# A change to a kernel

A Trainium2 kernel in Tile for eight cores. Each change is traced through the code before it is run; then its result is given, and at the end why.

## The inputs

From the reference program:

~~~python
D_MODEL = 1024
BATCH = 1
SEQ = 256
DEPTH = 1
DEC_BATCH = 1
DEC_SEQ = 2048
PAST_LEN = 128
D_MIX = D_MODEL
N_MIXERS = 4
D_BRANCH = D_MIX // N_MIXERS
N_GROUPS = 4
D_GROUP = D_BRANCH // N_GROUPS
POOL_WINDOWS = (2, 4, 8, 16)
CHUNK = 128
GRID_W = 64
NA_KH_MAX = 8
NA_KW = 16
N_IN_SLICES = 11
D_IN = N_IN_SLICES * D_BRANCH
RMS_EPS = 1e-6
LN_EPS = 1e-5
kernel_name = "hybrid_parallel_group_encoder"
_first_inputs = setup_float32
_narrow_inputs = setup_float32
_drawn_inputs = setup_float32
def setup_float32(seed: int = 0) -> dict:
    key = jax.random.key(0)
    ks = jax.random.split(key, 17)
    f32 = jnp.float32
    n = lambda k, s: jax.random.normal(k, s, f32)
    return {
        "x_prompt": n(ks[0], (BATCH, SEQ, D_MODEL)),
        "x_sample": n(ks[1], (DEC_BATCH, DEC_SEQ, D_MODEL)),
        "c_prompt": n(ks[2], (BATCH, D_MODEL)),
        "c_sample": n(ks[3], (DEC_BATCH, D_MODEL)),
        "norm_g": 1.0 + 0.02 * n(ks[4], (DEPTH, D_MODEL)),
        "w_ada": n(ks[5], (DEPTH, D_MODEL, 3 * D_MODEL)) * (0.5 * D_MODEL ** -0.5),
        "b_ada": 0.02 * n(ks[6], (DEPTH, 3 * D_MODEL)),
        "w_in": n(ks[7], (DEPTH, D_MODEL, D_IN)) * D_MODEL ** -0.5,
        "w_out": n(ks[8], (DEPTH, D_MIX, D_MODEL)) * D_MIX ** -0.5,
        "pool_w": n(ks[9], (DEPTH, N_GROUPS, D_GROUP, D_GROUP)) * D_GROUP ** -0.5,
        "pool_scale": 1.0 + 0.02 * n(ks[10], (DEPTH, D_BRANCH)),
        "sgu_norm_g": 1.0 + 0.02 * n(ks[11], (DEPTH, D_BRANCH)),
        "sgu_w": n(ks[12], (DEPTH, N_GROUPS, CHUNK, CHUNK)) * CHUNK ** -0.5,
        "sgu_b": 1.0 + 0.02 * n(ks[13], (DEPTH, N_GROUPS, CHUNK)),
        "fnet_w": n(ks[14], (DEPTH, N_GROUPS, D_GROUP, D_GROUP)) * D_GROUP ** -0.5,
        "na_rpb": 0.1 * n(ks[15], (DEPTH, N_GROUPS, 2 * NA_KH_MAX - 1, 2 * NA_KW - 1)),
        "final_norm_g": 1.0 + 0.02 * n(ks[16], (D_MODEL,)),
    }
def setup_float32(seed=0):
    import zlib
    import numpy as np
    out = dict(_first_inputs(seed))
    spreads = {}
    factors = {'norm_g': 8.0,
     'b_ada': 4.513,
     'pool_scale': 8.0,
     'sgu_norm_g': 8.0,
     'sgu_b': 8.0,
     'na_rpb': 8.0,
     'final_norm_g': 2.864}
    for name, (base, spread) in spreads.items():
        noise = np.random.default_rng([zlib.crc32(name.encode()), seed]).standard_normal(out[name].shape)
        drawn = base * np.exp(spread * noise) if base else spread * noise
        out[name] = __import__('jax').numpy.asarray(drawn.astype(out[name].dtype))
    for name, factor in factors.items():
        out[name] = (out[name] * factor).astype(out[name].dtype)
    return out
def setup_float32(seed=0):
    out = dict(_narrow_inputs(seed))
    wider = {'pool_scale': 4.62,
     'sgu_norm_g': 6.08,
     'sgu_b': 6.27,
     'na_rpb': 7.51,
     'final_norm_g': 3.37}
    for name, times in wider.items():
        mean = out[name].mean()
        out[name] = (mean + times * (out[name] - mean)).astype(out[name].dtype)
    return out
def setup_float32(seed=0):
    import zlib
    import numpy as np
    out = dict(_drawn_inputs(seed))
    spreads = {}
    factors = {}
    for name, (base, spread) in spreads.items():
        noise = np.random.default_rng([zlib.crc32(name.encode()), seed]).standard_normal(out[name].shape)
        drawn = base * np.exp(spread * noise) if base else spread * noise
        out[name] = __import__('jax').numpy.asarray(drawn.astype(out[name].dtype))
    for name, factor in factors.items():
        out[name] = (out[name] * factor).astype(out[name].dtype)
    return out
def setup_inputs():
    return {k: jnp.asarray(v).astype(jnp.bfloat16) for k, v in setup_float32(0).items()}
~~~

## The kernel

This version passes the check below. Parts that the changes do not touch are left out, as marked.

~~~python
import numpy as np
import ml_dtypes
from concourse import mybir
import concourse.bass as bass
from concourse.libnrt import PhysicalAddress, get_dma_mask_from_physical, logical_to_physical_core_id
BF = mybir.dt.bfloat16
F32 = mybir.dt.float32
AF = mybir.ActivationFunctionType
ALU = mybir.AluOpType
AX = ("core_a", "core_b", "hbm")
G8 = [list(range(8))]
NEG = -1.0e30
# ... lines 13 to 16 left out
def _tables():
# ... lines 18 to 23 left out
    ct = np.zeros((8, 128, 8, 2, 256))
# ... lines 25 to 30 left out
    pt = np.zeros((8, 128, 2, 2, 32))
# ... lines 32 to 58 left out
    for half in range(2):
        cc = 32 * half + 31 - np.arange(32)
# ... lines 61 to 64 left out
        cm[:, half] = np.tile(mm[:, (0 if half == 0 else 24):(40 if half == 0 else 64)], (4, 1))
# ... lines 66 to 73 left out
def kernel(tc, ins, outs):
    nc = tc.nc
    T = {k: nc.inline_tensor(v, name="tab_" + k) for k, v in _tables().items()}
    pid = nc.partition_id()
    POOLE = [mybir.EngineType.Pool]
    def popc(m):
        return bin(m).count("1")
    def phys(arm, rank):
        base = arm.logical - arm.logical % 8
        return PhysicalAddress.from_phys(
            logical_to_physical_core_id(base + rank, arm.pa.node_id, trn_type="TRN2"), arm.pa.node_id)
    def send(cc, arm, d, dst, src, sem, local=None):
        t = phys(arm, d)
        m = get_dma_mask_from_physical(arm.pa.phys, t.phys)
        cc.remote_dma(dst, src, remote_sem=sem, pid=t.pnc, routing_id=t.rid, dma_engine_mask=m, local_sem=local)
        return popc(m)
# ... lines 90 to 94 left out
    es = contextlib.ExitStack()
    with es:
        es.enter_context(tc.manual_schedule())
        sb = es.enter_context(tc.sbuf_pool(name="sb", bufs=1))
        wk = es.enter_context(tc.sbuf_pool(name="wk", bufs=2))
        ps = es.enter_context(tc.psum_pool(name="ps", bufs=8))
        def S(name, shape, dt=BF):
            return sb.tile(shape, dt, name=name)
        def P(shape, dt=F32, name="pb"):
            return ps.tile(shape, dt, name=name, tag="bank")
        xe = S("xe", [128, 2, 8, 256])
        wada = xe[:].rearrange("p a b c -> p (a b c)")[:, 0:3072].rearrange("p (k c) -> p k c", k=8)
        cvec = S("cvec", [128, 2, 8])
        xt = S("xt", [128, 3, 1024])
        bada = S("bada", [1, 384])
        wsrc = ins["w_ada"][0].rearrange("(p k) c -> p k c", k=8)
        nc.scalar.dma_start(out=cvec[:, 0, :], in_=ins["c_sample"][0].rearrange("(p k) -> p k", k=8))
# ... lines 112 to 136 stand in the diff
        zz = S("zz", [1, 128])
        nc.vector.memset(zz[:], 0.0)
        nc.gpsimd.dma_start(out=scr[0:1, 64:1924], in_=ins["na_rpb"].rearrange("o h a b -> o (h a b)"))
        pad = scr[0:1, 0:1]
        nc.gpsimd.dma_start(out=bass.AP(tensor=pad.tensor, offset=pad.offset, ap=[[2048, 1], [1924, 2], [1, 64]]), in_=zz[0:1, :].rearrange("o (a b) -> o a b", a=2))
        blob = S("blob", [128, 1076])
        nc.sync.dma_start(out=blob[:], in_=T["blob"][bass.ds(pid, 1)].rearrange("o p c -> (o p) c"))
# ... lines 144 to 151 left out
        for h in range(4):
            src = scr[0:1, 0:1]
            src = bass.AP(tensor=src.tensor, offset=src.offset + 64 - 24 + 465 * h, ap=[[1, 32], [31, 15], [1, 48]])
            nc.sync.dma_start(out=rtab[32 * h:32 * h + 32], in_=src)
        mhalf = S("mhalf", [128, 1], F32)
        nc.vector.memset(mhalf[:], -0.5)
        ones = S("ones", [1, 2])
# ... lines 159 to 164 stand in the diff
        nc.vector.memset(qbd[:], 0.0)
        pbias = S("pbias", [128, 4, 64])
        nc.vector.memset(pbias[:], NEG)
        pbufs = []
        for i in range(4):
# ... lines 170 to 180 stand in the diff
                nc.tensor.matmul(mps[:, t, :], wada[:, k, t * 128:(t + 1) * 128], csil[:, :, k], start=(k == 0), stop=False)
            nc.tensor.matmul(mps[:, t, :], bada[0:1, t * 128:(t + 1) * 128], ones[:], start=False, stop=True)
        mod_s = S("mod_s", [128, 3, 2], F32)
        junk = S("junk", [128, 1024])
        junk2 = S("junk2", [128, 1024])
        ssq = S("ssq", [128, 3], F32)
# ... lines 187 to 199 stand in the diff
        vE = S("vE", [128, 6, 256])
        kT = [S("kT%d" % ct, [128, 12, 64]) for ct in range(2)]
        landkp = S("landkp", [128, 8, 64])
        landpp = S("landpp", [128, 2, 768])
        kp = S("kp", [128, 2, 32])
        gx = S("gx", [128, 2, 256])
        pp = S("pp", [32, 3, 256])
        halo = [ap for tl in (kT[0], kT[1]) for ap in (tl[:, 0:4, :], tl[:, 8:12, :])] + [vE[:, 0:2, :], vE[:, 4:6, :]]
# ... lines 208 to 224 left out
        def plan_p(r):
            return [((r + j) % 8, landpp[32 * (r % 4):32 * (r % 4) + 32, r // 4, :], pp[:].rearrange("p a b -> p (a b)")) for j in range(8)]
        ces = es.enter_context(contextlib.ExitStack())
        coll = ces.enter_context(tc.collective(replica_groups=G8, shared_outs=[modl[:], landx[:], landkp[:], landpp[:]] + halo, sems=5))
        def exchange(plan, sem, acq):
            for arm in tc.SwitchCoreId(POOLE, n=128):
                r = arm.logical % 8
                sent[arm.logical] = sent.get(arm.logical, 0) + sum(send(coll, arm, d, dst, src, sem, coll.sems[4]) for d, dst, src in plan(r))
                coll.wait_inc(sem, expect(arm, plan), acquire=acq)
        sent = {}
        exchange(plan_m, coll.sems[0], [modl[:]])
        modv = modl[:].rearrange("p r (t i) -> p (r t) i", i=2)
        tpA = [P([128, 4, 256], BF), P([128, 4, 256], BF)]
        tpB = P([128, 8, 64], BF)
        for t in range(3):
            n = NTOK[t]
            nc.vector.tensor_scalar(out=xn[0:n, t], in0=xt[0:n, t], scalar1=rstd[0:n, t:t + 1], scalar2=None, op0=ALU.mult)
        for t in range(3):
            n = NTOK[t]
            for k in range(8):
                dst = tpA[k // 4][:, k % 4, t * 128:(t + 1) * 128] if t < 2 else tpB[:, k, :]
                nc.tensor.transpose(dst, xn[0:n, t, k * 128:(k + 1) * 128], ident[0:n, 0:n])
        cps = P([128, 16], BF)
# ... lines 248 to 264 stand in the diff
        for lo, hi, idx in ((256, 304, 1), (304, 320, 0)):
# ... lines 266 to 271 stand in the diff
        for a in range(4):
            nc.gpsimd.tensor_copy(out=bias[:, a], in_=btab[:, :, 3:11, :])
        nc.gpsimd.tensor_copy(out=pbias[:, :, bass.ds((pid % 2) * 24, 40)], in_=btab[:, bass.ds(pid % 2, 1), bass.ds(7 - pid // 2, 4), :].rearrange("p o r c -> p (o r) c"))
        def proj_ch(s, ct, n=288):
            p_ = P([128, 512])
            for k in range(8):
                nc.tensor.matmul(p_[:, 0:n], win[s][:, k, ct * 128:(ct + 1) * 128], hT[:, k, 0:n], start=(k == 0), stop=(k == 7))
            return p_
        def proj_tok(s, t):
            p_ = P([128, 512])
            for k in range(8):
                nc.tensor.matmul(p_[:, 0:256], hT[:, k, t * 128:t * 128 + 128], win[s][:, k, :], start=(k == 0), stop=(k == 7))
            return p_
        prm = P([128, 3, 2, 32])
        def proj_prm(i, s):
# ... lines 287 to 303 stand in the diff
        for a in range(4):
            for lo, hi, d0, c0 in ((0, 4 - a, 11, 0), (8 - a, 8, 3 - a, 2)):
                if hi <= lo:
                    continue
                v = bias[:, a, :, lo:hi, :]
                nc.vector.tensor_scalar(out=v, in0=v, scalar1=sel[:, c0 + 1:c0 + 2], scalar2=None, op0=ALU.mult)
                for half in range(2):
                    nc.vector.scalar_tensor_tensor(out=bias[:, a, half, lo:hi, :], in0=btab[:, half, d0:d0 + hi - lo, :], scalar=sel[:, c0:c0 + 1], in1=bias[:, a, half, lo:hi, :], op0=ALU.mult, op1=ALU.add)
        for t in range(2):
            p_ = proj_tok(C_IN, t)
            nc.scalar.copy(out=gx[:, t, :], in_=p_[:, 0:256])
# ... lines 315 to 320 stand in the diff
            nc.scalar.activation(out=gv[:, t], in_=p_[:, 0:256], func=AF.Gelu_apprx_tanh)
        proj_prm(2, B_V)
        load_win(D_G)
        for which, nm in ((0, "pool_w"), (1, "fnet_w")):
            for h in range(2):
                nc.sync.dma_start(out=bdw[64 * h:64 * h + 64, which, :, 64 * h:64 * h + 64],
                                  in_=ins[nm][0].rearrange("(ct h) c d -> h c ct d", h=2)[h])
        bB = S("bB", [128, 2, 128])
        for h in range(4):
            nc.sync.dma_start(out=bB[64 * (h % 2):64 * (h % 2) + 64, h // 2, :], in_=ins["sgu_b"][0, h:h + 1, :].broadcast_to([64, 128]))
        prs = S("prs", [128, 3, 2, 32])
        nc.vector.tensor_copy(out=prs[:], in_=prm[:])
        prt = P([32, 3, 2, 128], BF)
        for i in range(3):
            for ct in range(2):
                nc.tensor.transpose(prt[:, i, ct, :], prs[:, i, ct, :], ident[:])
        nc.scalar.activation(out=gv[0:32, 2], in_=prt[:, 2].rearrange("p a b -> p (a b)"), func=AF.Gelu_apprx_tanh)
# ... lines 338 to 368 stand in the diff
                sl = slice(64 * hh, 64 * hh + 64)
                src = p_[sl, 0:288].rearrange("p (t q) -> p t q", q=32)[:, :, ::-1]
                if hh:
# ... lines 372 to 377 stand in the diff
        for ct in range(2):
            p_ = proj_ch(A_IN, ct, 320)
            nc.scalar.copy(out=abuf[:, ct, 8:264], in_=p_[:, 0:256])
            nc.scalar.copy(out=abufp[:, ct, 8:40], in_=p_[:, 256:288])
            nc.vector.tensor_tensor(out=abufp[:, ct, 0:8], in0=p_[:, 288:296], in1=hmask[:, 0:8], op=ALU.mult)
            nc.vector.tensor_tensor(out=abufp[:, ct, 40:48], in0=p_[:, 296:304], in1=hmask[:, 8:16], op=ALU.mult)
            nc.vector.tensor_tensor(out=abuf[:, ct, 0:8], in0=p_[:, 304:312], in1=hmask[:, 16:24], op=ALU.mult)
# ... lines 385 to 396 stand in the diff
        xpp = P([128, 8, 32], BF)
        for k in range(8):
            nc.tensor.transpose(xpp[:, k, :], xt[0:32, 2, k * 128:(k + 1) * 128], ident[0:32, 0:32])
        nc.scalar.copy(out=xpT[:], in_=xpp[:])
        cps2 = P([128, 16], BF)
        nc.tensor.transpose(cps2[:, 0:12], rows[:], ident[0:12, 0:12])
        nc.vector.tensor_copy(out=cols[:, 8:12], in_=cps2[:, 8:12])
        pscale = cols[:, 8:10]
        sgug = cols[:, 10:12]
        pl = S("pl", [128, 2, 288])
        g_ = nc.gpsimd
        for buf, n, o in ((abuf, 256, 0), (abufp, 32, 256)):
            W = n + 16
            s2 = wk.tile([128, 2, 272], BF, name="s2")
            s4 = wk.tile([128, 2, 272], BF, name="s4")
            s8 = wk.tile([128, 272], BF, name="s8")
            s16 = wk.tile([128, 272], BF, name="s16")
            g_.tensor_tensor(out=s2[:, :, 1:W], in0=buf[:, :, 0:W - 1], in1=buf[:, :, 1:W], op=ALU.add)
            g_.tensor_tensor(out=s4[:, :, 2:W - 1], in0=s2[:, :, 1:W - 2], in1=s2[:, :, 3:W], op=ALU.add)
            g_.tensor_tensor(out=s8[:, 4:W - 3], in0=s4[:, 1, 2:W - 5], in1=s4[:, 1, 6:W - 1], op=ALU.add)
            g_.tensor_tensor(out=s16[:, 8:W - 8], in0=s8[:, 4:W - 12], in1=s8[:, 12:W - 4], op=ALU.add)
            for src, sl, ct in ((s2[0:64, 0], slice(0, 64), 0), (s4[64:128, 0], slice(64, 128), 0), (s8[0:64], slice(0, 64), 1), (s16[64:128], slice(64, 128), 1)):
# ... lines 419 to 426 stand in the diff
        def f_bu(ct):
            p_ = proj_ch(B_U, ct)
            return lambda: nc.scalar.activation(out=u[:, ct, :], in_=p_[:, 0:288], func=AF.Gelu_apprx_tanh)
        def f_gate(s, nm, ct):
            p_ = proj_ch(s, ct)
            def fin_():
                th = wk.tile([128, 288], BF, name="th")
                nc.scalar.activation(out=th[:], in_=p_[:, 0:288], func=AF.Tanh, scale=0.5)
                nc.vector.scalar_tensor_tensor(out=sg[nm][:, ct, :], in0=th[:], scalar=1.0, in1=p_[:, 0:288], op0=ALU.add, op1=ALU.mult)
                if nm == "b" and ct == 1:
                    nc.vector.tensor_tensor(out=u[:], in0=u[:], in1=sg["b"][:], op=ALU.mult)
            return fin_
        for ct in range(2):
            f_bu(ct)()
# ... lines 441 to 447 stand in the diff
            if tiles[j] is None:
                s_ps = P([128, 4, 64])
                for ct in range(2):
                    nc.tensor.matmul(s_ps[:], qbd[:, ct, 8].rearrange("p h q -> p (h q)"), landkp[:, :, ct * 32:ct * 32 + 32], start=(ct == 0), stop=(ct == 1))
                bb, W, pb = pbias[:], 256, ppb[:]
            else:
                a, half = tiles[j]
                kc0 = 24 * half
# ... lines 456 to 462 stand in the diff
            sc = wk.tile([128, 320], F32, name="sc")
            nm_ = wk.tile([128, 1], F32, name="nm_")
            fl = lambda ap: ap.rearrange("p r c -> p (r c)")
# ... lines 466 to 471 stand in the diff
            st_[j] = dg
        def att_tr(j):
            dg = st_[j]
            nb = 2 if tiles[j] is None else 4
            if tiles[j] is None:
# ... lines 477 to 488 stand in the diff
            if tiles[j] is None:
                ops = P([128, 2, 64])
                for ct in range(2):
                    for b in range(2):
                        nc.tensor.matmul(ops[:, ct, :], landpp[:, b, 256 + ct * 128:384 + ct * 128], pts[:, b, ct * 64:ct * 64 + 64], start=(b == 0), stop=(b == 1))
                for hh in range(2):
                    sl = slice(64 * hh, 64 * hh + 64)
                    nc.vector.tensor_tensor(out=yT[sl, 6:8, 256:288], in0=ops[sl, :, 32 * hh:32 * hh + 32][:, :, ::-1], in1=sg["d"][sl, :, 256:288], op=ALU.mult)
                return
            a, half = tiles[j]
            if half == 0:
                opst[a] = P([128, 2, 2, 64])
            ops = opst[a]
            vv = vE if a % 2 == 0 else vO
            for ct in range(2):
                for b in range(4):
                    nc.tensor.matmul(ops[:, ct, half, :], vv[:, a // 2 + b, ct * 128:(ct + 1) * 128], pts[:, b, ct * 64:ct * 64 + 64], start=(b == 0), stop=(b == 3))
            if half == 1:
                for hh in range(2):
                    sl = slice(64 * hh, 64 * hh + 64)
                    nc.vector.tensor_tensor(out=yT[sl, 6:8, a * 64:a * 64 + 64].rearrange("p c (h q) -> p c h q", q=32), in0=ops[sl, :, :, 32 * hh:32 * hh + 32][:, :, :, ::-1], in1=sg["d"][sl, :, a * 64:a * 64 + 64].rearrange("p c (h q) -> p c h q", q=32), op=ALU.mult)
        lx = landx[:].rearrange("p r (t c) -> p (r t) c", t=2)
        cw = S("cw", [128, 2, 2, 128])
        sc_s = float(1.0 / np.sqrt(2048.0 * 64.0))
        sc_p = float(1.0 / np.sqrt(256.0 * 64.0))
        pq = S("pq", [128, 2, 2, 288])
        def f_fold():
            nc.vector.tensor_tensor(out=xe[:, 0], in0=lx[:, 0:8, :], in1=lx[:, 8:16, :], op=ALU.add)
            nc.vector.tensor_tensor(out=xe[:, 1], in0=lx[:, 0:8, :], in1=lx[:, 8:16, :], op=ALU.subtract)
        def f_cw():
# ... lines 519 to 523 left out
        def f_dft(ct, f):
            p_ = P([128, 512])
            for par in range(2):
                for lt in range(8):
                    nc.tensor.matmul(p_[:, par * 128:(par + 1) * 128], xe[:, par, lt, ct * 128:(ct + 1) * 128], dft[:, lt, f, par * 128:(par + 1) * 128], start=(lt == 0), stop=(lt == 7))
            for lt in range(2):
                nc.tensor.matmul(p_[:, 256:288], landpp[:, lt, ct * 128:(ct + 1) * 128], dftp[:, lt, f, :], start=(lt == 0), stop=(lt == 1))
            def fin_():
                nc.scalar.mul(out=pq[:, f, ct, 0:256], in_=p_[:, 0:256], mul=sc_s)
                nc.scalar.mul(out=pq[:, f, ct, 256:288], in_=p_[:, 256:288], mul=sc_p)
            return fin_
# ... lines 535 to 538 left out
        def f_sgu0():
# ... lines 540 to 546 left out
        def f_sgu(ct):
            p_ = P([128, 2, 256])
            q_ = P([128, 64])
            for t in range(2):
                nc.tensor.matmul(p_[:, t, :], vnt[:, t, ct * 128:(ct + 1) * 128], swT[:, 2 * ct:2 * ct + 2, :], start=True, stop=True)
            nc.tensor.matmul(q_[:], landvn[:, ct * 128:(ct + 1) * 128], swTp[:, 2 * ct:2 * ct + 2, :], start=True, stop=True)
            def fin_():
                for hh in range(2):
                    sl = slice(64 * hh, 64 * hh + 64)
                    nc.vector.scalar_tensor_tensor(out=yT[sl, 2 + ct, 0:256].rearrange("p (t q) -> p t q", t=2), in0=p_[sl, :, hh * 128:hh * 128 + 128], scalar=sgug[sl, ct:ct + 1], in1=bB[sl, ct:ct + 1, :].broadcast_to([64, 2, 128]), op0=ALU.mult, op1=ALU.add)
# ... lines 557 to 646 stand in the diff
~~~

## The check

Each version is built for the chip and then run in the instruction-level simulator with its race detector on. The run must end, and the outputs must be finite and agree with the reference within bounds. A version can fail by a data race, a semaphore race, a deadlock, NaN or inf, wrong values, a read of memory that it has not written, or a refusal by the build. The simulator fills memory that was never written with NaN and refuses most reads of bytes that still belong to an earlier tile. Tile gives a tile its slot at its first write; tiles of one tag take their slots in the order in which the code first writes them, while other ready work may be reordered; a deadlock over slots is found when the kernel is built.

## Change 1, to the kernel above

~~~diff
--- before.py
+++ after.py
@@ -112,25 +112,25 @@
         nc.scalar.dma_start(out=cvec[:, 1, :], in_=ins["c_prompt"][0].rearrange("(p k) -> p k", k=8))
         nc.sync.dma_start(out=wada[:, 0:4], in_=wsrc[:, 0:4])
         nc.sync.dma_start(out=xt[:, 0, :], in_=ins["x_sample"][0, bass.ds(pid * 256, 128), :])
+        nc.sync.dma_start(out=xt[:, 1, :], in_=ins["x_sample"][0, bass.ds(pid * 256 + 128, 128), :])
         nc.sync.dma_start(out=wada[:, 4:8], in_=wsrc[:, 4:8])
-        nc.sync.dma_start(out=xt[:, 1, :], in_=ins["x_sample"][0, bass.ds(pid * 256 + 128, 128), :])
-        nc.gpsimd.dma_start(out=xt[0:32, 2, :], in_=ins["x_prompt"][0, bass.ds(pid * 32, 32), :])
-        nc.gpsimd.dma_start(out=xt[32:40, 2, :], in_=ins["x_prompt"][0, bass.ds((pid * 32 + 248) % 256, 8), :])
+        nc.scalar.dma_start(out=bada[:], in_=ins["b_ada"][:, :])
+        nc.scalar.dma_start(out=xt[0:32, 2, :], in_=ins["x_prompt"][0, bass.ds(pid * 32, 32), :])
+        nc.scalar.dma_start(out=xt[32:40, 2, :], in_=ins["x_prompt"][0, bass.ds((pid * 32 + 248) % 256, 8), :])
         nc.gpsimd.dma_start(out=xt[40:48, 2, :], in_=ins["x_prompt"][0, bass.ds((pid * 32 + 32) % 256, 8), :])
         nc.gpsimd.dma_start(out=xt[48:56, 2, :], in_=ins["x_sample"][0, bass.ds((pid * 256 + 2040) % 2048, 8), :])
         nc.gpsimd.dma_start(out=xt[56:64, 2, :], in_=ins["x_sample"][0, bass.ds((pid * 256 + 256) % 2048, 8), :])
         ident = S("ident", [128, 128])
         nc.sync.dma_start(out=ident[:], in_=T["ident"][:, :])
-        nc.sync.dma_start(out=bada[:], in_=ins["b_ada"][:, :])
         rows = S("rows", [12, 128])
         nc.sync.dma_start(out=rows[0:8], in_=ins["norm_g"][0].rearrange("(k p) -> k p", p=128))
         winb = S("winb", [128, 4, 8, 256])
         A_IN, A_G, B_U, B_V, B_G, C_IN, C_G, D_Q, D_K, D_V, D_G = range(11)
-        ORDER = (D_K, D_V, C_IN, B_V, D_Q, A_IN, B_U, D_G, B_G, A_G, C_G)
+        ORDER = (D_V, D_K, C_IN, B_V, D_Q, A_IN, B_U, D_G, B_G, A_G, C_G)
         win = {s: winb[:, i % 4] for i, s in enumerate(ORDER)}
         def load_win(s):
             nc.sync.dma_start(out=win[s], in_=ins["w_in"][0][:, s * 256:(s + 1) * 256].rearrange("(k p) c -> p k c", p=128))
-        load_win(D_K)
+        load_win(D_V)
         nc.sync.dma_start(out=rows[8:10], in_=ins["pool_scale"][0].rearrange("(k p) -> k p", p=128))
         nc.sync.dma_start(out=rows[10:12], in_=ins["sgu_norm_g"][0].rearrange("(k p) -> k p", p=128))
         scr = nc.dram_tensor("rpb_scr", [1, 2048], BF)
@@ -159,6 +159,11 @@
         nc.vector.memset(ones[:], 1.0)
         dmy = S("dmy", [1, 2])
         nc.scalar.activation(out=dmy[:], in_=ones[:], func=AF.Gelu_apprx_tanh)
+        cth = S("cth", [128, 2, 8])
+        nc.scalar.activation(out=cth[:], in_=cvec[:], func=AF.Tanh, scale=0.5)
+        csil = S("csil", [128, 2, 8])
+        nc.vector.scalar_tensor_tensor(out=csil[:], in0=cth[:], scalar=1.0, in1=cvec[:], op0=ALU.add, op1=ALU.mult)
+        nc.vector.tensor_scalar(out=csil[:], in0=csil[:], scalar1=0.5, scalar2=None, op0=ALU.mult)
         bdw = S("bdw", [128, 2, 2, 128])
         nc.vector.memset(bdw[:], 0.0)
         qbd = S("qbd", [128, 2, 9, 4, 32])
@@ -170,11 +175,6 @@
             pb = S("pb%d" % i, [128, 8, 64])
             nc.vector.memset(pb[:], 0.0)
             pbufs.append(pb)
-        cth = S("cth", [128, 2, 8])
-        nc.scalar.activation(out=cth[:], in_=cvec[:], func=AF.Tanh, scale=0.5)
-        csil = S("csil", [128, 2, 8])
-        nc.vector.scalar_tensor_tensor(out=csil[:], in0=cth[:], scalar=1.0, in1=cvec[:], op0=ALU.add, op1=ALU.mult)
-        nc.vector.tensor_scalar(out=csil[:], in0=csil[:], scalar1=0.5, scalar2=None, op0=ALU.mult)
         mps = P([128, 3, 2])
         for t in range(3):
             for k in range(8):
@@ -187,13 +187,12 @@
         rstd = S("rstd", [128, 3], F32)
         xn = S("xn", [128, 3, 1024])
         NTOK = (128, 128, 64)
+        nc.vector.memset(ssq[:], 1.0)
         nc.scalar.activation(out=junk[:], in_=xt[:, 0], func=AF.Square, accum_out=ssq[:, 0:1])
         nc.vector.tensor_tensor_reduce(out=junk2[:], in0=xt[:, 1], in1=xt[:, 1], scale=1.0, scalar=0.0, op0=ALU.mult, op1=ALU.add, accum_out=ssq[:, 1:2])
         nc.scalar.activation(out=junk[0:64], in_=xt[0:64, 2], func=AF.Square, accum_out=ssq[0:64, 2:3])
-        for t in range(3):
-            n = NTOK[t]
-            nc.vector.tensor_scalar(out=rstd[0:n, t:t + 1], in0=ssq[0:n, t:t + 1], scalar1=1.0 / 1024, scalar2=1e-6, op0=ALU.mult, op1=ALU.add)
-            nc.gpsimd.tensor_tensor(out=rstd[0:n, t:t + 1], in0=rstd[0:n, t:t + 1], in1=mhalf[0:n], op=ALU.pow)
+        nc.vector.tensor_scalar(out=rstd[:], in0=ssq[:], scalar1=1.0 / 1024, scalar2=1e-6, op0=ALU.mult, op1=ALU.add)
+        nc.gpsimd.tensor_tensor(out=rstd[:], in0=rstd[:], in1=mhalf[:].broadcast_to([128, 3]), op=ALU.pow)
         nc.vector.tensor_copy(out=mod_s[:], in_=mps[:])
         modl = S("modl", [128, 8, 6], F32)
         landx = S("landx", [128, 8, 512])
@@ -248,17 +247,17 @@
         nc.tensor.transpose(cps[:, 0:8], rows[0:8], ident[0:8, 0:8])
         cols = S("cols", [128, 16], F32)
         nc.vector.tensor_copy(out=cols[:, 0:8], in_=cps[:, 0:8])
-        for s in ORDER[1:4]:
-            nc.vector.tensor_copy(out=win[s][0:1, 0, 0:1], in_=modl[0:1, 7, 0:1])
-            load_win(s)
         amul = S("amul", [128, 8, 2], F32)
         nc.vector.scalar_tensor_tensor(out=amul[:], in0=modv[:, 8:16, :], scalar=1.0,
                                        in1=cols[:, 0:8].rearrange("p (k o) -> p k o", o=1).broadcast_to([128, 8, 2]),
                                        op0=ALU.add, op1=ALU.mult)
         hT = S("hT", [128, 8, 320])
+        for s in ORDER[1:4]:
+            nc.vector.tensor_copy(out=win[s][0:1, 0, 0:1], in_=modl[0:1, 7, 0:1])
+            load_win(s)
         for k in range(8):
             src = tpA[k // 4][:, k % 4, :]
-            if k % 2 == 0:
+            if k < 4:
                 nc.vector.tensor_scalar(out=hT[:, k, 0:256], in0=src, scalar1=amul[:, k, 0:1], scalar2=modv[:, k, 0:1], op0=ALU.mult, op1=ALU.add)
             else:
                 nc.scalar.activation(out=hT[:, k, 0:256], in_=src, func=AF.Identity, scale=amul[:, k, 0:1], bias=modv[:, k, 0:1])
@@ -266,6 +265,8 @@
             n = hi - lo
             nc.vector.tensor_tensor(out=hT[:, :, lo:hi], in0=tpB[:, :, lo - 256:hi - 256], in1=amul[:, :, idx:idx + 1].broadcast_to([128, 8, n]), op=ALU.mult)
             nc.vector.tensor_tensor(out=hT[:, :, lo:hi], in0=hT[:, :, lo:hi], in1=modv[:, 0:8, idx:idx + 1].broadcast_to([128, 8, n]), op=ALU.add)
+        gb = S("gb", [128, 8, 2])
+        nc.vector.tensor_scalar(out=gb[:], in0=modv[:, 16:24, :], scalar1=0.5, scalar2=None, op0=ALU.mult)
         for half in range(2):
             nc.gpsimd.tensor_tensor(out=btab[:, half], in0=rtab[:, :, 8 - 8 * half:48 - 8 * half], in1=cmask[:, half:half + 1, :].broadcast_to([128, 15, 40]), op=ALU.add)
         bias = S("bias", [128, 4, 2, 8, 40])
@@ -287,17 +288,31 @@
             for ct in range(2):
                 for k in range(8):
                     nc.tensor.matmul(prm[:, i, ct, :], win[s][:, k, ct * 128:(ct + 1) * 128], hT[:, k, 256:288], start=(k == 0), stop=(k == 7))
+        for t in range(2):
+            p_ = proj_tok(D_V, t)
+            nc.scalar.copy(out=vE[:, 2 + t, :], in_=p_[:, 0:256])
+        proj_prm(1, D_V)
+        load_win(D_Q)
         for ct in range(2):
             p_ = proj_ch(D_K, ct)
             nc.scalar.copy(out=kT[ct][:, 4:8, :].rearrange("p s c -> p (s c)"), in_=p_[:, 0:256])
             nc.vector.tensor_copy(out=kp[:, ct, :], in_=p_[:, 256:288])
-        load_win(D_Q)
-        for t in range(2):
-            p_ = proj_tok(D_V, t)
-            nc.scalar.copy(out=vE[:, 2 + t, :], in_=p_[:, 0:256])
         exchange(plan_kv, coll.sems[1], halo + [landkp[:]])
-        proj_prm(1, D_V)
         load_win(A_IN)
+        gBt = S("gBt", [128, 1024])
+        gB = gBt[:]
+        for hf in range(2):
+            gps = P([128, 512])
+            for k in range(4):
+                nc.tensor.matmul(gps[:, k * 128:(k + 1) * 128], gb[:, 4 * hf + k, 0:1].broadcast_to([128, 128]), ident[:], start=True, stop=True)
+            nc.scalar.copy(out=gB[:, hf * 512:(hf + 1) * 512], in_=gps[:])
+        wout = S("wout", [128, 8, 1024])
+        dft = S("dft", [128, 8, 2, 256])
+        fng = S("fng", [128, 1024])
+        dsrc = T["dft"][bass.ds(pid, 1)].rearrange("o p a b c -> (o p) a b c")
+        def load_wout(i):
+            nc.sync.dma_start(out=wout[:, 2 * i:2 * i + 2], in_=ins["w_out"][0].rearrange("(k p) c -> p k c", p=128)[:, 2 * i:2 * i + 2])
+        load_wout(0)
         sguw = S("sguw", [128, 4, 128])
         nc.sync.dma_start(out=sguw[:], in_=ins["sgu_w"][0].rearrange("h p q -> p h q"))
         nc.vector.tensor_copy(out=sel[:], in_=blob[:, 32:36])
@@ -315,6 +330,7 @@
         exchange(plan_x, coll.sems[2], [landx[:]])
         proj_prm(0, C_IN)
         load_win(B_U)
+        load_wout(1)
         gv = S("gv", [128, 3, 256], F32)
         for t in range(2):
             p_ = proj_tok(B_V, t)
@@ -338,31 +354,15 @@
         nc.vector.tensor_copy(out=pp[:, 0:2, :].rearrange("p a b -> p (a b)"), in_=prt[:, 0:2].rearrange("p a b c -> p (a b c)"))
         vnt = S("vnt", [128, 2, 256])
         mv = S("mv", [128, 3, 2], F32)
+        nc.vector.memset(mv[:], 1.0)
         lrs = S("lrs", [128, 3], F32)
         for t in range(3):
             n = 128 if t < 2 else 32
             st = wk.tile([128, 6], F32, name="st")
             nc.vector.bn_stats(out=st[0:n], in_=gv[0:n, t])
             nc.vector.bn_aggr(out=mv[0:n, t], in_=st[0:n])
-            nc.vector.tensor_scalar(out=lrs[0:n, t:t + 1], in0=mv[0:n, t, 1:2], scalar1=1e-5, scalar2=None, op0=ALU.add)
-            nc.gpsimd.tensor_tensor(out=lrs[0:n, t:t + 1], in0=lrs[0:n, t:t + 1], in1=mhalf[0:n], op=ALU.pow)
-        for t in (2, 0, 1):
-            n = 128 if t < 2 else 32
-            dst = vnt[:, t, :] if t < 2 else pp[:, 2, :]
-            nc.vector.tensor_scalar(out=dst, in0=gv[0:n, t], scalar1=mv[0:n, t, 0:1], scalar2=lrs[0:n, t:t + 1], op0=ALU.subtract, op1=ALU.mult)
-        exchange(plan_p, coll.sems[3], [landpp[:]])
-        vO = S("vO", [128, 5, 256])
-        nc.gpsimd.dma_start(out=vO[0:64], in_=vE[64:128, 0:5, :])
-        nc.gpsimd.dma_start(out=vO[64:128], in_=vE[0:64, 1:6, :])
-        gb = S("gb", [128, 8, 2])
-        nc.vector.tensor_scalar(out=gb[:], in0=modv[:, 16:24, :], scalar1=0.5, scalar2=None, op0=ALU.mult)
-        gBt = S("gBt", [128, 1024])
-        gB = gBt[:]
-        for hf in range(2):
-            gps = P([128, 512])
-            for k in range(4):
-                nc.tensor.matmul(gps[:, k * 128:(k + 1) * 128], gb[:, 4 * hf + k, 0:1].broadcast_to([128, 128]), ident[:], start=True, stop=True)
-            nc.scalar.copy(out=gB[:, hf * 512:(hf + 1) * 512], in_=gps[:])
+        nc.vector.tensor_scalar(out=lrs[:], in0=mv[:, :, 1], scalar1=1e-5, scalar2=None, op0=ALU.add)
+        nc.gpsimd.tensor_tensor(out=lrs[:], in0=lrs[:], in1=mhalf[:].broadcast_to([128, 3]), op=ALU.pow)
         for ct in range(2):
             p_ = proj_ch(D_Q, ct)
             for hh in range(2):
@@ -372,6 +372,14 @@
                     nc.scalar.mul(out=qbd[sl, ct, :, 2 * ct + hh, :], in_=src, mul=0.125)
                 else:
                     nc.vector.tensor_scalar(out=qbd[sl, ct, :, 2 * ct + hh, :], in0=src, scalar1=0.125, scalar2=None, op0=ALU.mult)
+        for t in (2, 0, 1):
+            n = 128 if t < 2 else 32
+            dst = vnt[:, t, :] if t < 2 else pp[:, 2, :]
+            nc.vector.tensor_scalar(out=dst, in0=gv[0:n, t], scalar1=mv[0:n, t, 0:1], scalar2=lrs[0:n, t:t + 1], op0=ALU.subtract, op1=ALU.mult)
+        exchange(plan_p, coll.sems[3], [landpp[:]])
+        vO = S("vO", [128, 5, 256])
+        nc.gpsimd.dma_start(out=vO[0:64], in_=vE[64:128, 0:5, :])
+        nc.gpsimd.dma_start(out=vO[64:128], in_=vE[0:64, 1:6, :])
         load_win(B_G)
         abuf = S("abuf", [128, 2, 272])
         abufp = S("abufp", [128, 2, 48])
@@ -385,12 +393,8 @@
             nc.vector.tensor_tensor(out=abuf[:, ct, 264:272], in0=p_[:, 312:320], in1=hmask[:, 24:32], op=ALU.mult)
         load_win(A_G)
         xpT = S("xpT", [128, 8, 32])
-        wout = S("wout", [128, 8, 1024])
-        dft = S("dft", [128, 8, 2, 256])
-        fng = S("fng", [128, 1024])
-        dsrc = T["dft"][bass.ds(pid, 1)].rearrange("o p a b c -> (o p) a b c")
-        for i in range(4):
-            nc.sync.dma_start(out=wout[:, 2 * i:2 * i + 2], in_=ins["w_out"][0].rearrange("(k p) c -> p k c", p=128)[:, 2 * i:2 * i + 2])
+        load_wout(2)
+        load_wout(3)
         for i in range(2):
             nc.sync.dma_start(out=dft[:, 4 * i:4 * i + 4], in_=dsrc[:, 4 * i:4 * i + 4])
         nc.sync.dma_start(out=fng[:], in_=ins["final_norm_g"][:].rearrange("(o d) -> o d", o=1).broadcast_to([128, 1024]))
@@ -419,8 +423,10 @@
                 g_.tensor_tensor(out=pl[sl, ct, o:o + n], in0=src[:, 8:8 + n], in1=icnt[sl, ct, o:o + n], op=ALU.mult)
             g_.tensor_tensor(out=pl[:, :, o:o + n], in0=pl[:, :, o:o + n], in1=buf[:, :, 8:8 + n], op=ALU.subtract)
         wos = S("wos", [128, 8, 1024])
-        for k in range(8):
+        for k in range(5):
             g_.tensor_tensor(out=wos[:, k, :], in0=wout[:, k, :], in1=gB, op=ALU.mult)
+        def f_wos(k):
+            nc.vector.tensor_tensor(out=wos[:, k, :], in0=wout[:, k, :], in1=gB, op=ALU.mult)
         yT = S("yT", [128, 8, 288])
         u = S("u", [128, 2, 288])
         sg = {nm: S("sg_" + nm, [128, 2, 288]) for nm in "abcd"}
@@ -441,7 +447,7 @@
         load_win(C_G)
         fill = [lambda ct=ct, s=s, nm=nm: f_gate(s, nm, ct) for s, nm in ((D_G, "d"), (B_G, "b"), (A_G, "a"), (C_G, "c")) for ct in range(2)]
         ppb = S("ppb", [128, 4, 64])
-        tiles = [None] + [(a, half) for a in (0, 2, 1, 3) for half in range(2)]
+        tiles = [None] + [(a, half) for a in range(4) for half in range(2)]
         st_ = {}
         opst = {}
         def att_scores(j):
@@ -456,7 +462,7 @@
                 s_ps = P([128, 8, 40])
                 for ct in range(2):
                     nc.tensor.matmul(s_ps[:], qbd[:, ct, 2 * a + half].rearrange("p h q -> p (h q)"), kT[ct][:, a:a + 8, kc0:kc0 + 40], start=(ct == 0), stop=(ct == 1))
-                bb, W, pb = bias[:, a, half], 320, pbufs[half * 2 + a // 2][:, :, kc0:kc0 + 40]
+                bb, W, pb = bias[:, a, half], 320, pbufs[half * 2 + a % 2][:, :, kc0:kc0 + 40]
             st_[j] = (s_ps, bb, W, pb)
         def att_softmax(j):
             s_ps, bb, W, pb = st_[j]
@@ -466,6 +472,9 @@
             nc.vector.tensor_tensor_reduce(out=sc[:, 0:W], in0=fl(s_ps[:]), in1=fl(bb), scale=-1.0, scalar=3.0e38, op0=ALU.add, op1=ALU.min, accum_out=nm_[:])
             sm = wk.tile([128, 1], F32, name="sm")
             nc.scalar.activation(out=pb, in_=sc[:, 0:W].rearrange("p (r c) -> p r c", c=W // (8 if W == 320 else 4)), func=AF.Exp, scale=-1.0, bias=nm_[:], accum_out=sm[:])
+            st_[j] = sm
+        def att_diag(j):
+            sm = st_[j]
             nc.vector.reciprocal(out=sm[:], in_=sm[:])
             dg = wk.tile([128, 128], BF, name="dg")
             nc.vector.tensor_scalar(out=dg[:], in0=ident[:], scalar1=sm[:], scalar2=None, op0=ALU.mult)
@@ -477,12 +486,12 @@
                 pb = ppb
             else:
                 a, half = tiles[j]
-                pb = pbufs[half * 2 + a // 2]
+                pb = pbufs[half * 2 + a % 2]
             pt = P([128, 4, 128])
             for b in range(nb):
                 nc.tensor.matmul(pt[:, b, :], pb[:, 2 * b:2 * b + 2, :].rearrange("p r c -> p (r c)"), dg[:], start=True, stop=True)
             pts = wk.tile([128, 4, 128], BF, name="pts")
-            (nc.scalar.copy if j % 2 else nc.vector.tensor_copy)(out=pts[:, 0:nb], in_=pt[:, 0:nb])
+            nc.scalar.copy(out=pts[:, 0:nb], in_=pt[:, 0:nb])
             st_[j] = pts
         def att_pv(j):
             pts = st_[j]
@@ -557,90 +566,125 @@
                     nc.vector.scalar_tensor_tensor(out=yT[sl, 2 + ct, 256:288], in0=q_[sl, hh * 32:hh * 32 + 32], scalar=sgug[sl, ct:ct + 1], in1=bBp[sl, ct, :], op0=ALU.mult, op1=ALU.add)
                 nc.vector.tensor_tensor(out=yT[:, 2 + ct, :], in0=yT[:, 2 + ct, :], in1=u[:, ct, :], op=ALU.mult)
             return fin_
-        extra = {1: [f_sgu0], 2: [f_fold, f_cw], 4: [lambda: f_sgu(0)], 5: [lambda: f_sgu(1)], 7: [lambda: f_dft(0, 0)], 8: [lambda: f_dft(0, 1)], 9: [lambda: f_dft(1, 0)], 10: [lambda: f_dft(1, 1)]}
+        def f_poolproj():
+            for ct in range(2):
+                p_ = P([128, 512])
+                nc.tensor.matmul(p_[:, 0:288], bdw[:, 0, ct, :], pl[:, ct, :], start=True, stop=True)
+                nc.vector.scalar_tensor_tensor(out=yT[:, ct, :], in0=p_[:, 0:288], scalar=pscale[:, ct:ct + 1], in1=sg["a"][:, ct, :], op0=ALU.mult, op1=ALU.mult)
+        def f_fz():
+            for ct in range(2):
+                p_ = P([128, 512])
+                for f in range(2):
+                    nc.tensor.matmul(p_[:, 0:288], cw[:, f, ct, :], pq[:, f, ct, :], start=(f == 0), stop=(f == 1))
+                nc.vector.tensor_tensor(out=yT[:, 4 + ct, 0:256].rearrange("p (m r) -> p r m", r=2), in0=p_[:, 0:256].rearrange("p (r m) -> p r m", r=2), in1=sg["c"][:, ct, 0:256].rearrange("p (m r) -> p r m", r=2), op=ALU.mult)
+                nc.vector.tensor_tensor(out=yT[:, 4 + ct, 256:288], in0=p_[:, 256:288], in1=sg["c"][:, ct, 256:288], op=ALU.mult)
+        fin = [wout[:], winb[:].rearrange("p a b c -> p (a b c)").rearrange("p (r d) -> p r d", r=8)]
+        finp = hT[:].rearrange("p a b -> p (a b)")[:, 0:2048].rearrange("p (t d) -> p t d", t=2)
+        fo = [xn[:, t] for t in range(3)]
+        KO = (0, 1, 2, 3, 4, 5, 6, 7)
+        def out_sq(c, n, half):
+            nc.scalar.activation(out=junk[0:n, c * 512:(c + 1) * 512], in_=half, func=AF.Square, accum_out=fsq[c][0:n])
+        fsq = [S("fsq%d" % c, [128, 1], F32) for c in range(2)]
+        def out_norm(t, halves, n):
+            for c in range(2):
+                out_sq(c, n, halves[c])
+            fs = wk.tile([128, 2], F32, name="fs")
+            nc.vector.tensor_scalar(out=fs[0:n, 0:1], in0=fsq[0][0:n], scalar1=fsq[1][0:n], scalar2=1.0 / 1024, op0=ALU.add, op1=ALU.mult)
+            nc.vector.tensor_scalar(out=fs[0:n, 0:1], in0=fs[0:n, 0:1], scalar1=1e-6, scalar2=None, op0=ALU.add)
+            nc.gpsimd.tensor_tensor(out=fs[0:n, 1:2], in0=fs[0:n, 0:1], in1=mhalf[0:n], op=ALU.pow)
+            for c in range(2):
+                cs = slice(c * 512, (c + 1) * 512)
+                nc.vector.scalar_tensor_tensor(out=fo[t][0:n, cs], in0=halves[c], scalar=fs[0:n, 1:2], in1=fng[0:n, cs], op0=ALU.mult, op1=ALU.mult)
+        halves = [[], []]
+        def f_out(t, c):
+            cs = slice(c * 512, (c + 1) * 512)
+            p_ = P([128, 512])
+            halves[t].append(p_[:])
+            nc.tensor.matmul(p_[:], ident[:], xt[:, t, cs], start=True, stop=False)
+            for q, k in enumerate(KO):
+                nc.tensor.matmul(p_[:], yT[:, k, t * 128:(t + 1) * 128], wos[:, k, cs], start=False, stop=(q == 7))
+        pst = {}
+        def f_po():
+            po = P([128, 8, 32])
+            for j in range(8):
+                for q, k in enumerate(KO):
+                    nc.tensor.matmul(po[:, j, :], wout[:, k, j * 128:(j + 1) * 128], yT[:, k, 256:288], start=(q == 0), stop=(q == 7))
+            rp = S("rp", [128, 8, 32], F32)
+            rpb = S("rpb", [128, 8, 32])
+            def fin_():
+                nc.vector.tensor_tensor(out=rp[:], in0=po[:], in1=gb[:, :, 1:2].broadcast_to([128, 8, 32]), op=ALU.mult)
+                nc.vector.tensor_tensor(out=rpb[:], in0=rp[:], in1=xpT[:], op=ALU.add)
+            pst["rpb"] = rpb
+            return fin_
+        def f_po2():
+            pot = P([32, 8, 128], BF)
+            for j in range(8):
+                nc.tensor.transpose(pot[:, j, :], pst["rpb"][:, j, :], ident[:])
+            potf = pot[:].rearrange("p a b -> p (a b)")
+            pst["pot"] = [potf[:, 0:512], potf[:, 512:1024]]
+        def close_first():
+            for arm in tc.SwitchCoreId(POOLE, n=128):
+                coll.wait_inc(coll.sems[4], sent[arm.logical], acquire_for_writing=[mod_s[:], kp[:], gx[:], pp[:], kT[0][:, 4:8, :], kT[1][:, 4:8, :], vE[:, 2:4, :]], block_collective=True)
+            ces.close()
+        F = lambda fn, *x: (lambda: fn(*x))
+        extra = {
+            0: fill[0:2], 1: fill[2:4] + [f_sgu0], 2: fill[4:6] + [F(f_sgu, 0), f_fold], 3: fill[6:8] + [F(f_sgu, 1), f_cw],
+            4: [F(f_dft, 0, 0), F(f_dft, 0, 1), f_poolproj],
+            5: [F(f_dft, 1, 0), F(f_dft, 1, 1)],
+            6: [f_fz, f_po], 7: [f_po2, F(f_out, 0, 0)], 8: [F(f_out, 0, 1)],
+        }
+        wosk = {2: [5], 3: [6], 4: [7]}
         NT = len(tiles)
+        gcol = {}
         for j in range(NT + 2):
             if j < NT:
                 att_scores(j)
                 att_softmax(j)
-            fe = [fill[j]()] if j < len(fill) else []
-            fe += [g() for g in extra.get(j, [])]
+            fe = [g() for g in extra.get(j, [])]
             if 1 <= j <= NT:
                 att_tr(j - 1)
+            if 2 <= j:
+                att_pv(j - 2)
             for f in fe:
                 if f:
                     f()
-            if 2 <= j:
-                att_pv(j - 2)
-        for ct in range(2):
-            p_ = P([128, 512])
-            nc.tensor.matmul(p_[:, 0:288], bdw[:, 0, ct, :], pl[:, ct, :], start=True, stop=True)
-            nc.vector.scalar_tensor_tensor(out=yT[:, ct, :], in0=p_[:, 0:288], scalar=pscale[:, ct:ct + 1], in1=sg["a"][:, ct, :], op0=ALU.mult, op1=ALU.mult)
-        for ct in range(2):
-            p_ = P([128, 512])
-            for f in range(2):
-                nc.tensor.matmul(p_[:, 0:288], cw[:, f, ct, :], pq[:, f, ct, :], start=(f == 0), stop=(f == 1))
-            nc.vector.tensor_tensor(out=yT[:, 4 + ct, 0:256].rearrange("p (m r) -> p r m", r=2), in0=p_[:, 0:256].rearrange("p (r m) -> p r m", r=2), in1=sg["c"][:, ct, 0:256].rearrange("p (m r) -> p r m", r=2), op=ALU.mult)
-            nc.vector.tensor_tensor(out=yT[:, 4 + ct, 256:288], in0=p_[:, 256:288], in1=sg["c"][:, ct, 256:288], op=ALU.mult)
-        fin = [wout[:], winb[:].rearrange("p a b c -> p (a b c)").rearrange("p (r d) -> p r d", r=8)]
-        finp = hT[:].rearrange("p a b -> p (a b)")[:, 0:2048].rearrange("p (t d) -> p t d", t=2)
-        fo = [xn[:, t] for t in range(3)]
-        KO = (0, 1, 2, 3, 6, 7, 4, 5)
-        def out_norm(t, halves, n):
-            fs = wk.tile([128, 4], F32, name="fs")
-            for c in range(2):
-                nc.scalar.activation(out=junk[0:n, c * 512:(c + 1) * 512], in_=halves[c], func=AF.Square, accum_out=fs[0:n, c:c + 1])
-            nc.vector.tensor_tensor(out=fs[0:n, 2:3], in0=fs[0:n, 0:1], in1=fs[0:n, 1:2], op=ALU.add)
-            nc.vector.tensor_scalar(out=fs[0:n, 2:3], in0=fs[0:n, 2:3], scalar1=1.0 / 1024, scalar2=1e-6, op0=ALU.mult, op1=ALU.add)
-            nc.gpsimd.tensor_tensor(out=fs[0:n, 3:4], in0=fs[0:n, 2:3], in1=mhalf[0:n], op=ALU.pow)
-            for c in range(2):
-                cs = slice(c * 512, (c + 1) * 512)
-                nc.vector.scalar_tensor_tensor(out=fo[t][0:n, cs], in0=halves[c], scalar=fs[0:n, 3:4], in1=fng[0:n, cs], op0=ALU.mult, op1=ALU.mult)
-        po = P([128, 8, 32])
-        for j in range(8):
-            for q, k in enumerate(KO):
-                nc.tensor.matmul(po[:, j, :], wout[:, k, j * 128:(j + 1) * 128], yT[:, k, 256:288], start=(q == 0), stop=(q == 7))
-        rp = S("rp", [128, 8, 32], F32)
-        rpb = S("rpb", [128, 8, 32])
-        nc.vector.tensor_tensor(out=rp[:], in0=po[:], in1=gb[:, :, 1:2].broadcast_to([128, 8, 32]), op=ALU.mult)
-        nc.vector.tensor_tensor(out=rpb[:], in0=rp[:], in1=xpT[:], op=ALU.add)
-        pot = P([32, 8, 128], BF)
-        for j in range(8):
-            nc.tensor.transpose(pot[:, j, :], rpb[:, j, :], ident[:])
-        potf = pot[:].rearrange("p a b -> p (a b)")
+            for k in wosk.get(j, []):
+                f_wos(k)
+            if j == 6:
+                close_first()
+                gl = [finp, fin[0], fin[1]]
+                gcol["es"] = es.enter_context(contextlib.ExitStack())
+                cc = gcol["es"].enter_context(tc.collective(replica_groups=G8, shared_outs=gl, sems=15))
+            if j < NT:
+                att_diag(j)
+            if j == 7:
+                out_norm(2, pst["pot"], 32)
+                for arm in tc.SwitchCoreId(POOLE, n=128):
+                    r = arm.logical % 8
+                    send(cc, arm, 0, finp[32 * (r % 4):32 * (r % 4) + 32, r // 4, :], fo[2][0:32, :], cc.sems[0])
+            if j == 8:
+                out_norm(0, halves[0], 128)
+                for arm in tc.SwitchCoreId(POOLE, n=128):
+                    r = arm.logical % 8
+                    if r:
+                        send(cc, arm, 0, fin[0][:, r, :], fo[0], cc.sems[r])
+        f_out(1, 0)
+        f_out(1, 1)
+        out_norm(1, halves[1], 128)
         for arm in tc.SwitchCoreId(POOLE, n=128):
             r = arm.logical % 8
-            coll.wait_inc(coll.sems[4], sent[arm.logical], acquire_for_writing=[mod_s[:], kp[:], gx[:], pp[:], kT[0][:, 4:8, :], kT[1][:, 4:8, :], vE[:, 2:4, :]], block_collective=True)
-        ces.close()
-        gl = [finp, fin[0], fin[1]]
-        halves = [[], []]
-        for t in range(2):
-            for c in range(2):
-                cs = slice(c * 512, (c + 1) * 512)
-                p_ = P([128, 512])
-                halves[t].append(p_[:])
-                nc.tensor.matmul(p_[:], ident[:], xt[:, t, cs], start=True, stop=False)
-                for q, k in enumerate(KO):
-                    nc.tensor.matmul(p_[:], yT[:, k, t * 128:(t + 1) * 128], wos[:, k, cs], start=False, stop=(q == 7))
-        with tc.collective(replica_groups=G8, shared_outs=gl, sems=3) as cc:
-            for i in range(3):
-                if i == 0:
-                    out_norm(2, [potf[:, 0:512], potf[:, 512:1024]], 32)
-                else:
-                    out_norm(i - 1, halves[i - 1], 128)
-                for arm in tc.SwitchCoreId(POOLE, n=128):
-                    r = arm.logical % 8
-                    if i == 0:
-                        send(cc, arm, 0, finp[32 * (r % 4):32 * (r % 4) + 32, r // 4, :], fo[2][0:32, :], cc.sems[0])
-                    elif r:
-                        send(cc, arm, 0, fin[i - 1][:, r, :], fo[i - 1], cc.sems[i])
-            for i in range(3):
-                for arm in tc.SwitchCoreId(POOLE, n=128):
-                    if arm.logical % 8 == 0:
-                        inc = sum(popc(get_dma_mask_from_physical(phys(arm, s_).phys, arm.pa.phys)) for s_ in range(0 if i == 0 else 1, 8))
-                        cc.wait_inc(cc.sems[i], inc, acquire=[gl[i]])
-        nc.scalar.dma_start(out=outs[0][0].rearrange("(t p) d -> p t d", p=128), in_=finp)
+            if r:
+                send(cc, arm, 0, fin[1][:, r, :], fo[1], cc.sems[7 + r])
+        for arm in tc.SwitchCoreId(POOLE, n=128):
+            if arm.logical % 8 == 0:
+                pc = lambda s_: popc(get_dma_mask_from_physical(phys(arm, s_).phys, arm.pa.phys))
+                cc.wait_inc(cc.sems[0], sum(pc(s_) for s_ in range(8)), acquire=[finp])
+                for t in range(2):
+                    for r in range(1, 8):
+                        cc.wait_inc(cc.sems[7 * t + r], pc(r), acquire=[fin[t][:, r, :]])
         for t in range(2):
             nc.sync.dma_start(out=outs[1][0, 128 * t:128 * t + 128, :], in_=fo[t])
             for r in range(1, 8):
                 (nc.sync if r % 2 == 0 else nc.scalar).dma_start(out=outs[1][0, 256 * r + 128 * t:256 * r + 128 * t + 128, :], in_=fin[t][:, r, :])
+            if t == 0:
+                nc.scalar.dma_start(out=outs[0][0].rearrange("(t p) d -> p t d", p=128), in_=finp)
~~~

### Trace

1. The diff in order:
   - Input DMAs: `xt`, `bada` change queues. `ORDER` swaps `D_V` and `D_K`, so `win` slots 0 and 1 swap.
   - `cth`, `csil` move above the memsets.
   - `ssq` gets a memset; `rstd` is computed as [128, 3] at once.
   - Reloads of `ORDER[1:4]` move below `amul`; the `hT` split becomes `k < 4`; `gb` moves up.
   - D_V is projected before D_K; the kv exchange follows both; `gBt`, `wout`, `dft`, `fng`, `load_wout` move up.
   - `mv` memset, full-width `lrs`; the D_Q block precedes `vnt` and the p exchange.
   - `wos` k 0 to 4 stay on GpSimd, 5 to 7 go to Vector through `f_wos`.
   - Attention order becomes a = 0..3, `pbufs` index uses `a % 2`; `att_diag` splits off; `pts` is copied by Scalar.
   - Tail: pool, fnet, prompt and first output work move into the loop through `extra`; the first collective closes at j = 6; the second has 15 semaphores and per-row acquires; new `fsq0`, `fsq1`.

2. Do the window slots still follow their readers? The `i % 4` rule gives D_V 0, D_K 1, C_IN 2, B_V 3, D_Q 0, A_IN 1, B_U 2, D_G 3, B_G 0, A_G 1, C_G 2. `load_win(D_Q)` stands after both D_V token projections and `proj_prm(1, D_V)`. `load_win(A_IN)` stands after both D_K trips. `load_win(B_G)` stands after the D_Q block. Each overwrite follows the last read of its slot in code order, so Tile orders it.

3. Does the full-width `rstd` read unwritten bytes? The third square writes `ssq[0:64, 2:3]` only. `nc.vector.memset(ssq[:], 1.0)` fills rows 64 to 127. Those rows give about 1/1024, power -0.5, finite. The scales read only `rstd[0:n, t:t + 1]`. The same holds for `mv`: `memset(mv[:], 1.0)` covers `mv[32:128, 2]`, and `vnt` uses `lrs[0:n]`. GpSimd `pow` takes `mhalf[:].broadcast_to([128, 3])`, an SBUF operand with step 0; nothing in PSUM.

4. Early names. `csil` reads `cvec`, whose loads are earlier. `gb` reads `modv`, defined after `exchange(plan_m, ...)`, and is itself written before `gps` uses it. `wout`'s pair 0 is loaded after the tile exists; pairs 2 and 3 before `wos`. The `hT` split leaves `tpA[0]` to Vector and `tpA[1]` to Scalar, so the two banks have one reader engine each. The kv exchange follows the writes of `vE[:, 2:4]`, `kT` and `kp`.

5. `prm` is one bank holding several groups; the order is now i = 1, 0, 2. Each group of eight matmuls completes before the next `start`. The Trainium skill's PSUM page says a start clears bits over the bank, not data, so finished groups survive. Nothing is left open across them.

6. Attention state. `att_softmax(j)` leaves `st_[j] = sm`; `att_diag(j)`, run after `att_tr(j - 1)`, puts `dg` there; `att_tr(j)` runs in trip j + 1. Trip 0: scores, softmax, diag. Trip 1: scores(1), softmax(1), tr(0), diag(1). Trip 8: scores(8), softmax(8), tr(7), pv(6), diag(8). Trip 9: tr(8), pv(7). Trip 10: pv(8). Every stage runs once for j = 0..8. For the two-buffer tags, trip j holds `pts` of j-2 and j-1 only, and pv(j-2) frees the older before tr(j) writes. `sm` of j-1 has been consumed by diag(j-1). `dg` of j-1 is read by tr(j-1) before diag(j).

7. `pbufs`: (0,0) 0, (0,1) 2, (1,0) 1, (1,1) 3, (2,0) 0. The writer and `att_tr` both use `half * 2 + a % 2`. A buffer always has the same half, so the zero columns outside `kc0:kc0 + 40` stay zero. The reuse comes four tiles later. `vO` is now needed at tile (1,0), j = 3, pv in trip 5; its DMAs stand before the loop.

8. Is every in-loop read after its write? `sg` d is finished in trip 0, b in 1, a in 2, c in 3. pv(0) in trip 2 needs d: done. `f_sgu` fins in trips 2 and 3 need `u` times b: trip 1. `f_poolproj` in trip 4 needs a: trip 2. `f_dft` needs `f_fold` of trip 2. `f_fz` in trip 6 needs `cw` (trip 3) and `pq` (fins of 4 and 5) and c. `f_po` follows `f_fz` in the same list; `yT[:, 6:8, 256:288]` comes from pv(0). `f_po2` in trip 7 reads `rpb` written by the fin of trip 6.

9. Does `f_out(0, 0)` in trip 7 read `yT` too early? Tokens 0 to 127 are a = 0 and 1. Tile (1,1) is j = 4, and pv(4) runs in trip 6. `wos` k 5, 6, 7 are written in trips 2, 3, 4 by `wosk`; 0 to 4 before the loop. `f_out(1, *)` runs after trip 10, which did pv(8), tile (3,1). All eight k are there.

10. Could the eight PSUM slots lock up? Long-lived tiles by trip:
   - Trip 2: two gate tiles, `p_` and `q_` of `f_sgu`, then `pt` and `ops`: 6, plus a scores tile whose softmax is already issued.
   - Trip 3: two gates, two sgu, `pt`, `opst[0]`: 6, with `f_cw` left out, so its tiles are not seen.
   - Trip 4: `opst[0]`, two dft, two pool tiles read at once, `pt`.
   - Trip 6: `opst[1]`, two fnet tiles read at once, `po`, `pt`.
   - Trip 7: `pot`, one output half, `opst[2]`, `pt`.
   - Trip 8: two halves, `opst[2]`, `pt`.
   The printed counts stay within 8, and readers of older tiles are not queued behind the new writes.

11. The early close. Peers' sends into `kT` halos, `vE`, `landkp`, `landpp`, `landx` were all acquired by the four exchanges. `close_first` waits on `coll.sems[4]` for `sent[...]`, complete since plan_p. Trips 7 and 8 still read `kT`, and pv reads `vE`; no send into them remains. Reading a shared region after its context ends is also what the old tail did with `fin`, though with its own collective.

12. Can remote rows land on live bytes? `finp` is `hT`, last read by the gates in trip 3. `fin[1]` is `winb`, last read there too. `fin[0]` is `wout`: read by `wos` through trip 4 and by `f_po` in trip 6, whose matmuls precede the `tc.collective(... shared_outs=gl, sems=15)` entry. `f_out` uses `wos`. No later local access precedes the acquires.

13. Semaphores of the second collective: index 0 for the prompt, r = 1..7 for t = 0, 7 + r = 8..14 for t = 1; the highest is 14 of 15. Rank 0 waits `sum(pc(s_) for s_ in range(8))` on 0, where all eight send, and `pc(r)` on `7 * t + r`, where only rank r sends. The mask comes from the same two physical addresses on both sides. One sender per semaphore leaves no ambiguous wait. Slices of a shared region in `acquire=` are new; the rows lie inside `fin[t]`.

14. `out_norm`: `fsq[1][0:n]` is an fp32 [n, 1] pointer scalar beside an immediate, legal on Vector. `fsq` is reused for 2, 0, 1; Tile orders Scalar's next write after Vector's read. `halves[0]` has both entries by trip 8, `halves[1]` after the loop. Space grows by a few bytes.

15. No fault follows from the printed lines. The riskiest access is the remote write into `wout` and `winb` during the attention loop; it is closed by the entry standing after `f_po` and by the use of `wos` in `f_out`. What stays open is the builder's handling of the close at j = 6 and of sliced acquires. The forecast is a pass.

Verdict before the run: it passes the check (chance of passing: 77 in 100).

### Result

The version passed the check.

## Why change 1 passed

A near version read memory that it had not written, or went out of bounds:

~~~text
concourse.bass_interp.WorkerFailure: Worker process crashed during simulation: 1 (exit code 1), 3 (exit code 1)
Worker 1 raised RuntimeError: Attempt to read data for sbuf tensor pq_6029 (id: 87) accessed memory that's uninitialized
(The other workers' errors are in this exception's `raised`, and on stderr.)
~~~

From that version to this one:

~~~diff
--- before.py
+++ after.py
@@ -631,6 +631,6 @@
             0: fill[0:2], 1: fill[2:4] + [f_sgu0], 2: fill[4:6] + [F(f_sgu, 0), f_fold], 3: fill[6:8] + [F(f_sgu, 1), f_cw],
             4: [F(f_dft, 0, 0), F(f_dft, 0, 1), f_poolproj],
-            5: [F(f_dft, 1, 0), F(f_dft, 1, 1), f_fz],
-            6: [f_po], 7: [f_po2, F(f_out, 0, 0)], 8: [F(f_out, 0, 1)],
+            5: [F(f_dft, 1, 0), F(f_dft, 1, 1)],
+            6: [f_fz, f_po], 7: [f_po2, F(f_out, 0, 0)], 8: [F(f_out, 0, 1)],
         }
         wosk = {2: [5], 3: [6], 4: [7]}
@@ -651,5 +651,5 @@
             for k in wosk.get(j, []):
                 f_wos(k)
-            if j == 5:
+            if j == 6:
                 close_first()
                 gl = [finp, fin[0], fin[1]]
~~~

The likeliest place to break was `f_fz`, which reads all of `pq`: for each `ct` its matmuls take `pq[:, f, ct, :]`. Those bytes are written only by the `fin_` that `f_dft(ct, f)` returns.

The loop runs every body of a trip first, in `fe = [g() for g in extra.get(j, [])]`, and the returned functions only later, in `for f in fe:`. Of what the `fin_` calls write, a body therefore may read only what those of earlier trips wrote.

Here trip 4 writes `pq` for ct 0 and trip 5 for ct 1. `6: [f_fz, f_po]` places the read one trip later. `f_fz` writes its `yT` rows in its own body, so `f_po` may follow it in the same list.

The near version had `f_fz` in trip 5's list, behind `F(f_dft, 1, 1)`. Its body ran before that trip's `fin_` calls, so the ct 1 half of `pq` was unwritten: "sbuf tensor pq_6029 ... accessed memory that's uninitialized". The rule comes from the printed loop, and the message names the buffer.

The same two versions also differ in `if j == 5:` against `if j == 6:`. The earlier collective would have opened `wout` to peers while `f_po` had still to read it in trip 6; no run shows that as a fault.

The trace in hindsight. The forecast was right. Step 8 decided it: "`pq` (fins of 4 and 5)" with `f_fz` in trip 6.

Step 13 is false where it says "One sender per semaphore". Semaphore 0 has eight senders, as the same step states; indices 1 to 14 have one each. The wait on 0 holds because its count is the sum over all eight.

The last clause of step 10 is false too: in trip 2 the reads of the gate and `f_sgu` tiles stand in `for f in fe:`, behind `att_tr` and `att_pv`, which write the newer `pt` and `ops`. The printed counts, which stay within 8, carry that step.

Step 10 rested partly on the left-out body of `f_cw`, and step 12 on what entry into the second collective orders, which is not printed. The pass settles the builder's and the simulator's view of the early close at j = 6, the row slices in `acquire=` and the PSUM slots. It settles nothing about the chip.

To carry over. When work is moved into a loop that runs all of a trip's bodies before the functions they return, check that no body reads what a returned function of its own trip, or of a later one, is the first to write.
